# A change to a kernel

A Trainium2 kernel in raw Bass. Each change is traced through the code before it is run; then its result is given, and at the end why.

## The inputs

From the reference program:

~~~python
D_MODEL = 1024
BATCH = 1
SEQ = 256
DEPTH = 1
MLA_HEADS = 8
MLA_Q_RANK = 384
MLA_KV_RANK = 256
MLA_NOPE_DIM = 128
MLA_ROPE_DIM = 64
MLA_V_DIM = D_MODEL // MLA_HEADS
ROPE_THETA = 10000.0
Q_BLOCK = 128
DIL_GROUPS = ((128, 1), (512, 4), (2048, 16))
DIL_HEADS = 8
DIL_HEAD_DIM = D_MODEL // DIL_HEADS
N_DIL_HEADS = len(DIL_GROUPS) * DIL_HEADS
REL_BUCKETS = 32
REL_MAX_DIST = 1024
N_EXPERTS = 16
EC_CAPACITY_FACTOR = 2
D_FF_EXPERT = 2 * D_MODEL
N_BRANCHES = 2
NORM_EPS = 1e-6
NEG_INF = -1e30
COLS_DIL = len(DIL_GROUPS) * 3 * DIL_HEADS * DIL_HEAD_DIM
SPLIT_SIZES = (MLA_Q_RANK, MLA_KV_RANK, MLA_ROPE_DIM, COLS_DIL, N_BRANCHES * D_MODEL)
D_IN = sum(SPLIT_SIZES)
DEPTH_2 = 2
N_MIXERS = 2
N_SSD_LAYERS = (DEPTH_2 + N_MIXERS - 1) // N_MIXERS
N_LRU_LAYERS = DEPTH_2 // N_MIXERS
SSD_EXPAND = 2
SSD_D_INNER = SSD_EXPAND * D_MODEL
SSD_HEADDIM = 64
SSD_HEADS = SSD_D_INNER // SSD_HEADDIM
SSD_GROUPS = 4
SSD_HPG = SSD_HEADS // SSD_GROUPS
SSD_D_STATE = 128
def setup_inputs(seed=0):
    out = dict(first_inputs(seed))
    for name, value in second_inputs(seed + 1).items():
        if name != "x":
            out[name + "_2"] = value
    return out
def setup_inputs(seed=0):
    import zlib
    import numpy as np
    out = dict(_drawn_inputs(seed))
    spreads = {}
    factors = {'g_norm_mix': 6.433,
     'g_q_lat': 8.0,
     'g_kv_lat': 8.0,
     'g_norm_ffn': 3.61,
     'ssd_conv_b_2': 3.615,
     'lru_b_in_2': 2.698,
     'lru_conv_b_2': 2.911,
     'lru_b_gx_2': 26.328,
     'lru_b_ga_2': 46.653,
     'lru_b_out_2': 3.82,
     'ffn_conv_b_2': 4.27}
    for name, (base, spread) in spreads.items():
        noise = np.random.default_rng([zlib.crc32(name.encode()), seed]).standard_normal(out[name].shape)
        drawn = base * np.exp(spread * noise) if base else spread * noise
        out[name] = __import__('jax').numpy.asarray(drawn.astype(out[name].dtype))
    for name, factor in factors.items():
        out[name] = (out[name] * factor).astype(out[name].dtype)
    return out
~~~

## The kernel

This version passes the check below. Parts that the changes do not touch are left out, as marked.

~~~python
from contextlib import ExitStack
import concourse.bass as bass
from concourse import mybir
F32 = mybir.dt.float32
BF16 = mybir.dt.bfloat16
I32 = mybir.dt.int32
ALU = mybir.AluOpType
ACT = mybir.ActivationFunctionType
AX = mybir.AxisListType
P = 128
T = 256
TC = T // P
# ... lines 13 to 17 left out
HEADS, NOPE, ROPE = 8, 128, 64
GROUPS = 3
# ... lines 20 to 25 left out
BUCKETS = 32
BUCKET_IDS = [b for b in range(BUCKETS) if b != BUCKETS // 2]
N_BUCKETS = len(BUCKET_IDS)
BUCKET_STARTS = (15, 27, 50, 91, 166, 305, 559)
# ... lines 30 to 146 left out
A_TILES = early_tiles()
def proj_done(sems, used, t):
    name, j, _, is_last = A_TILES[t]
# ... lines 150 to 183 left out
NORM = norm_list()
# ... lines 185 to 205 left out
def program(nc, A, out):
    with ExitStack() as ctx:
# ... lines 208 to 220 left out
        tiny = sb("tiny", 720)
        zb = sb("zb", P, BF16)
        PS = ctx.enter_context(nc.psum_tensor("PS", [P, 8, 512], F32))
# ... lines 224 to 226 left out
        ident, ones, tri, after, rot = (cst(n) for n in ("ident", "ones", "tri", "after", "rot"))
        tri_ones = const[:, 128:384]
# ... lines 229 to 248 left out
        KG = (T, 64, 16)
        KC = sum(KG)
# ... lines 251 to 264 left out
        dist, delta = view(arena, S8 + 8 * T, 2, T), view(arena, S8 + 10 * T, 2, T)
# ... lines 266 to 271 left out
        bucket = view(arena, MISC + 2048, 2, KC)
        onehot = [view(arena, MISC + 2720 + 640 * i, 2, T + 64) for i in range(2)]
        fold_tmp = arena[:, MISC + 3360:MISC + 3360 + P]
        spread = arena[0:16, S4 + 7 * 1024:S4 + 7 * 1024 + 512]
        far_hot = view(arena, MISC + 1024, 4, T)
        far_bucket = arena[0:16, MISC + 7904:MISC + 8160]
        far_bias = arena[:, MISC + 8160:MISC + 8416]
        far = far_bias.rearrange("p (c j h) -> p c h j", c=TC, h=HEADS)
        table = arena[:, MISC + 4064:MISC + 4832]
        dmask = view(arena, MISC + 4832, 2, 512)
# ... lines 282 to 291 left out
        shift, shift16 = tiny[:, 120:121], tiny[:, 232:248]
        gi = tiny[:, 336:368]
# ... lines 294 to 317 left out
        rtok = tiny[:, 112:114]
# ... lines 319 to 330 left out
        w_ada, w_in = krows(A["w_ada"][0]), krows(A["w_in"][0])
        w_uq, w_ukv, w_out = krows(A["w_uq"][0]), krows(A["w_ukv"][0]), krows(A["w_out"][0])
        w_router = krows(A["w_router"][0])
        w_gate = A["w_gate"][0].rearrange("e (p k) n -> p e k n", k=KD)
        w_up = A["w_up"][0].rearrange("e (p k) n -> p e k n", k=KD)
        w_down = A["w_down"][0].rearrange("e (f p q) n -> p (e f) q n", p=P, q=4)
        ssd_w_in, ssd_w_out = krows(A["ssd_w_in_2"][0]), krows(A["ssd_w_out_2"][0])
        lru_w_in, lru_w_out = krows(A["lru_w_in_2"][0]), krows(A["lru_w_out_2"][0])
        lru_gx = A["lru_w_gx_2"][0].rearrange("h i j -> i h j")
        lru_ga = A["lru_w_ga_2"][0].rearrange("h i j -> i h j")
        def pt_count(a):
            return min(a, 8) + 2 * max(a - 8, 0)
        def row_piece(name, r0, tile, p, n):
            a = A[name]
            return rows[p:p + n, tile, :], bass.AP(a.tensor, a.offset + r0 * P, [[P, n], [1, P]])
        block = ctx.enter_context(nc.Block())
        @block.sync
        def _(sp):
            def load(name, j, dst, src):
                if ST.frees[name][j]:
                    sp.wait_ge(used, ST.frees[name][j])
                sp.dma_start(dst, src).then_inc(slot_in[ST.slots[name][j]], 16)
# ... lines 353 to 359 left out
            def load_dil(j):
                for half in range(2):
                    q, i = (2 * j + half) // 9, (2 * j + half) % 9
                    panel = 3 * (i // 2) + i % 2 if i < 6 else 3 * (i - 6) + 2
                    c = COL_DIL + panel * D + 256 * q
                    load("dil", j, at("dil", j, 8, 256, 2048 * half), w_in[:, :, c:c + 256])
            def small(dst, src):
                sp.dma_start(dst, src).then_inc(s["small_loaded"], 16)
            sp.dma_start(const[:, :], A["shape_const"]).then_inc(s["const_loaded"], 16)
            for piece in PIECES[:EARLY]:
                sp.dma_start(*row_piece(*piece)).then_inc(s["early_loaded"], 16)
# ... lines 371 to 376 stand in the diff
            for piece in PIECES[EARLY:]:
                small(*row_piece(*piece))
            small(dtb, bass.AP(A["ssd_dt_bias_2"].tensor, 0, [[0, P], [1, SSD_H]]))
            small(alog, bass.AP(A["ssd_a_log_2"].tensor, 0, [[0, P], [1, SSD_H]]))
            for hh in range(2):
                with nc.allow_non_contiguous_dma(reason="16 values a partition"):
                    sp.dma_start(dskip[64 * hh:64 * hh + 64, :],
                                  bass.AP(A["ssd_d_2"].tensor, hh, [[0, 64], [2, 16]])
                                  ).then_inc(s["small_loaded"], 16)
            with nc.allow_non_contiguous_dma(reason="16 values a row"):
                sp.dma_start(wr[:, :, 0:N_EXP], w_router).then_inc(s["router_in"], 16)
# ... lines 388 to 391 left out
            def expert_panel(e, j, r):
                si = MOE_SLOT[r]
                if j < 8:
                    src = (w_gate, w_up)[j // 4][:, bass.ds(e, 1), 2 * (j % 4):2 * (j % 4) + 2, :].rearrange("p o k n -> p (o k) n")
                    dst = slot(si, 2, 2048)
                else:
                    src = w_down[:, bass.ds(4 * e + j - 8, 1), :, :].rearrange("p o k n -> p (o k) n")
                    dst = slot(si, 4, D)
                sp.dma_start(dst, src).then_inc(slot_in[si], 16)
            for j in range(18):
# ... lines 402 to 404 left out
                if j == 13:
                    sp.wait_ge(s["s_read"], 12)
# ... lines 407 to 409 left out
            def last_panel(j, dst):
                sp.dma_start(dst, w_down[:, 4 * N_EXP - 4 + j, :, :]).then_inc(s["extra_in"], 16)
            p0 = ST.first["moe"]
            for q in range(1, RING_MOE):
                phys = MOE_SLOT[q]
                if q == RING_MOE - 1:
                    sp.wait_ge(s["mix_ready"], 8)
                    sp.wait_ge(s["lgt_ps"], 1)
                    last_panel(2, misc_panel)
                if phys < RING_A:
                    sp.wait_ge(used, ST.moe_frees[q])
                elif phys == 5:
                    sp.wait_ge(s["s_read"], 16)
                else:
                    sp.wait_ge(s["o_ps"], 16)
                    sp.wait_ge(s["oa_gated"], 1)
                expert_panel(0, q, q)
            sp.wait_ge(s["ss_ps"], NORM["ffn1"][0] + 1)
            sp.wait_ge(used, ST.pos["out"][1] + 1)
            last_panel(3, so_panel)
            with sp.Fori(0, 5) as i:
                for v in range(36):
                    sp.wait_ge(used, 36 * i + p0 + v + 1)
                    expert_panel(3 * i + (9 + v) // 12, (9 + v) % 12, v % RING_MOE)
            for q in range(N_PANELS - 3, N_PANELS - 2):
                sp.wait_ge(used, p0 + q - RING_MOE + 1)
# ... lines 436 to 446 left out
            def ffn_stream(name, layer):
                up, down = krows(A["ffn_w_up_2"][layer]), krows(A["ffn_w_down_2"][layer])
                q0 = ST.first[name]
                def part(i, j):
                    b, kind = 2 * i + j // 3, j % 3
                    if kind < 2:
                        sp.dma_start(slot(TAIL_SLOT[j], 8, 512), up[:, :, bass.ds(512 * b + kind * D_FF, 512)]
                                     ).then_inc(slot_in[TAIL_SLOT[j]], 16)
                    else:
                        sp.dma_start(slot(TAIL_SLOT[j], 4, D), down[:, bass.ds(4 * b - 4, 4), :]).then_inc(slot_in[TAIL_SLOT[j]], 16)
                for j in (0, 1, 3, 4, 5):
                    if ST.frees[name][j]:
                        sp.wait_ge(used, ST.frees[name][j])
                    part(0, j)
                with sp.Fori(1, 4) as i:
                    for j in range(6):
                        sp.wait_ge(used, q0 + 6 * i + j - 5)
                        part(i, j)
                sp.wait_ge(used, q0 + 19)
                sp.dma_start(slot(TAIL_SLOT[0], 4, D), down[:, 28:32, :]).then_inc(slot_in[TAIL_SLOT[0]], 16)
# ... lines 467 to 471 left out
            sp.dma_start(slot(g, NL, P, NL * P), lru_ga).then_inc(slot_in[g], 16)
# ... lines 473 to 475 left out
            ffn_stream("ffn1", 1)
            for i in range(4):
                half, c = i // 2, i % 2
                sp.wait_ge(s["out_ev"], i + 1)
                sp.dma_start(out[0, c * P:(c + 1) * P, 512 * half:512 * half + 512],
                             xout[:, c, 512 * half:512 * half + 512]).then_inc(s["out_stored"], 16)
            sp.wait_ge(s["out_stored"], 64)
        @block.gpsimd
        def _(pool):
# ... lines 485 to 492 left out
                if layer == 0:
                    pool.wait_ge(s["x_new"], 32)
                    pool.memset(pads[:, :, 0:3], 0.0).then_inc(s["pads_zero"], 1)
        @block.scalar
        def _(act):
# ... lines 498 to 506 stand in the diff
                              A["rel_bias"][:, 2 * HEADS:3 * HEADS]).then_inc(s["bias_in"], 16)
            def cols_copy(b, tiles):
                for t in tiles:
                    n = used_rows(t)
                    ins = act.activation(cols[:, P * t:P * t + n], PS[:, b, P * (t % 4):P * (t % 4) + n], ACT.Copy)
# ... lines 512 to 519 left out
            def squares(name, src, ready, dst=sq, bias_col=None):
                for p in range((NORM[name][1] + 1) // 2):
# ... lines 522 to 524 left out
                    n = min(2, NORM[name][1] - 2 * p)
# ... lines 526 to 533 left out
            def root(name):
                i, _, width, _ = NORM[name]
# ... lines 536 to 538 left out
                act.activation(stdt[:, :], PS[:, norm_bank(name), 0:T], ACT.Sqrt, bias=eps,
                               scale=1.0 / width).then_inc(s["std_ready"], 1)
            def norm_act(name, src, ready, first=(), bias_col=None):
                for sem, v in first:
                    act.wait_ge(s[sem], v)
                act.wait_ge(s["ss_ps"], NORM[name][0])
# ... lines 545 to 567 left out
            act.wait_ge(s["pos_done"], 1)
# ... lines 569 to 575 left out
            act.activation(far_bias.rearrange("p (i j h) -> p j i h", j=4, h=HEADS),
                           PS[:, 0:4, 0:64].rearrange("p j (i h) -> p j i h", h=HEADS), ACT.Copy
# ... lines 578 to 591 left out
            for h in range(HEADS):
# ... lines 593 to 601 left out
            def exps(a):
# ... lines 603 to 606 left out
                for c in range(TC):
# ... lines 608 to 611 left out
            def pt_copy(a):
                act.wait_ge(s["pt_ps"], a + 1)
                if a >= 2:
                    act.wait_ge(s["o_ps"], a - 1)
                if a < 8:
                    act.activation(probT[a % 2][:, 0:512], PS[:, 2 * (a % 2) + 1, :], ACT.Copy).then_inc(s["pt_ev"], 1)
                else:
                    for b in range(2):
                        act.activation(probT[a % 2][:, 512 * b:512 * b + 512], PS[:, 2 * (a % 2) + b, :],
                                       ACT.Copy).then_inc(s["pt_ev"], 1)
            for a in range(HEADS + 2):
                if a < HEADS:
                    exps(a)
                    evac(38 + a, gbT[:, a, :])
                if 1 <= a <= HEADS:
                    pt_copy(a - 1)
# ... lines 628 to 633 left out
            for q in range(4):
                a0 = 8 + 2 * q
                for i in range(18):
# ... lines 637 to 646 left out
                    if q and i == 0:
                        pt_copy(a0 - 2)
                    if q and i == 2:
                        pt_copy(a0 - 1)
                    if i == (14 if q < 3 else 13):
# ... lines 652 to 659 stand in the diff
            root("ffn1")
            act.activation(tiny[:, 119:120], eps, ACT.Exp)
            act.wait_ge(s["mod_ready"], 5)
            def h2_affine(k):
                act.wait_ge(s["h2_part"], k // 2 + 1)
# ... lines 665 to 674 left out
            for c in range(TC):
# ... lines 676 to 695 left out
            act.wait_ge(s["ss_ps"], NORM["final"][0])
# ... lines 697 to 707 left out
            act.wait_ge(s["rstd_ready"], NORM["mix_pre0"][0])
            act.activation(stdt[:, :], var, ACT.Sqrt, bias=eps, scale=1.0 / D).then_inc(s["std_ready"], 1)
# ... lines 710 to 728 left out
            def group_squares(g):
                act.wait_ge(s["ss_ps"], NORM[f"ssd{g}"][0])
# ... lines 731 to 750 left out
            def post_act(name, bias_col=None):
                b0, r = 0 if name == "mix_post0" else 4, POST.index(name)
                act.wait_ge(s["ss_ps"], NORM[name][0])
# ... lines 754 to 807 left out
            for h in range(NL):
                act.wait_ge(*tile_done(s, used, "lg_gate_ps", ["lru_g"], h))
                for half, (dst, b) in enumerate(((gx, "lru_b_gx_2"), (ga, "lru_b_ga_2"))):
                    act.activation(dst[:, h, :], PS[:, h % 4, T * half:T * half + T], ACT.Sigmoid,
# ... lines 812 to 825 left out
            ffn_act("ffn1", 1)
# ... lines 827 to 831 left out
            act.wait_ge(s["ss_ps"], NORM["ffn_post1"][0] + 1)
            act.wait_ge(s["rstd_ready"], NORM["ffn_post1"][0])
            act.activation(stdt[:, 0:2].rearrange("p (c o) -> p c o", o=1), PS[:, 4:6, 0:1], ACT.Sqrt, bias=eps,
                           scale=1.0 / D).then_inc(s["std_ready"], 1)
        @block.tensor
        def _(pe):
            def arrived(name, j):
                pe.wait_ge(slot_in[ST.slots[name][j]], ST.need[name][j])
            def tile(dst, pairs, last_sem=None, inc=1, norm=None):
                dsts = dst if isinstance(dst, list) else [dst]
                n = len(pairs) // len(dsts)
                for i, (l, r) in enumerate(pairs):
                    if norm:
                        pe.wait_ge(s["h_ready"], NORM[norm][3] + i + 1)
# ... lines 846 to 849 left out
            def square_sum(name, src):
                _, chunks, _, _ = NORM[name]
                for k in range(chunks):
                    if k % 2 == 0:
                        pe.wait_ge(s["sq_ready"], PIECE0[name] + k // 2 + 1)
                    mm = pe.matmul(PS[:, norm_bank(name), 0:T], ones, src[:, k, :], start=(k == 0),
                                   stop=(k == chunks - 1))
                mm.then_inc(s["ss_ps"], 1)
            def norm_pe(name):
                pe.wait_ge(s["std_ready"], NORM[name][0])
                square_sum(name, sq)
            def rows_turn(b, tiles):
                for t in tiles:
                    n = used_rows(t)
                    mm = pe.transpose(PS[:, b, P * (t % 4):P * (t % 4) + n], rows[0:n, t, :], ident[0:n, 0:n])
# ... lines 865 to 868 left out
            pe.wait_ge(s["x_loaded"], 32)
            for d in range(KD):
                for c in range(TC):
                    mm = pe.transpose(PS[:, 2 + d // 2, T * (d % 2) + P * c:T * (d % 2) + P * c + P],
                                      xtok[:, c, P * d:P * d + P], ident)
# ... lines 874 to 879 stand in the diff
                if jj == 0 and g:
                    pe.wait_ge(s["mod_ready"], 2 if g == 1 else 3)
                w = slot(ST.slots["ada"][j], 2, 2048)
                for kk in range(2):
                    k = 2 * jj + kk
# ... lines 885 to 888 left out
                mm.then_inc(used, ST.incs["ada"][j])
            def ada_turn(g):
                pe.wait_ge(s["ada_row"], g + 1)
                for n in range(4):
                    mm = pe.transpose(PS[:, 7, P * n:P * n + P], arow[:, P * n:P * n + P], ident)
# ... lines 894 to 906 stand in the diff
                if is_first:
                    arrived(name, j)
                if t >= 3:
                    pe.wait_ge(s["pj_ev"], t - 2)
                dsts = dst if isinstance(dst, list) else [dst]
# ... lines 912 to 918 left out
                else:
                    mm.then_inc(s["pj_ps"], 1)
            def pbank(t, n=T):
                return PS[:, 4 + t % 3, 0:n]
            w = slot(ST.slots["mla_in"][0], 8, Q_RANK)
# ... lines 924 to 930 stand in the diff
                        mm = pe.matmul(PS[:, m // 2, T * (m % 2):T * (m % 2) + T],
                                       spread[:, P * m:P * m + P], far_bucket, start=True, stop=True)
                        if m % 2:
                            mm.then_inc(s["far_ps"], 1)
            w = slot(ST.slots["mla_in"][1], 8, 320)
# ... lines 936 to 940 left out
            for i in range(2 * 4):
                for j in range(4):
                    r = slice(32 * j, 32 * j + 32)
                    mm = pe.matmul(PS[:, j, HEADS * i:HEADS * i + HEADS],
# ... lines 945 to 959 left out
            for k in range(2):
                pe.wait_ge(s["sq_ready"], PIECE0["lat_kv"] + 1)
                mm = pe.matmul(PS[:, 7, 0:T], ones, sq[:, 4 + k, :], start=(k == 0), stop=(k == 1))
# ... lines 963 to 992 left out
            for t in range(34, 38):
                gate_tile(t)
                if t == 34:
                    pe.wait_ge(s["small_loaded"], 16 * (len(PIECES) - EARLY + 4))
                    rows_turn(2, range(1, 4))
                    pe.wait_ge(s["std_ready"], 2)
                    rows_turn(3, range(4, N_TILES))
            def mla_scores(a):
                if a >= 2:
                    pe.wait_ge(s["p_exp"], 2 * a - 2)
                r = slice(64 * (a % 2), 64 * (a % 2) + 64)
                for c in range(TC):
                    q, dst = slice(P * c, P * c + P), PS[:, 2 * (a % 2), T * c:T * c + T]
# ... lines 1006 to 1008 left out
            def mla_turn(a):
# ... lines 1010 to 1012 left out
                for c in range(TC):
                    for kc in range(TC):
                        mm = pe.transpose(PS[:, 2 * (a % 2) + 1, T * kc + P * c:T * kc + P * c + P],
                                          prob[a % 2][:, c, P * kc:P * kc + P], ident)
                mm.then_inc(s["pt_ps"], 1)
            def mla_values(a):
                pe.wait_ge(s["pt_ev"], a + 1)
                for kc in range(TC):
# ... lines 1021 to 1027 left out
            pe.wait_ge(s["std_ready"], 3)
            for a in range(HEADS + 2):
                if a < HEADS:
                    mla_scores(a)
                    gate_tile(38 + a)
                if 1 <= a <= HEADS:
# ... lines 1034 to 1045 left out
            def dil_scores(a):
# ... lines 1047 to 1051 left out
                for c in range(TC):
                    b, q = 2 * (a % 2) + c, slice(P * c, P * c + P)
# ... lines 1054 to 1057 left out
            def dil_turn(a):
                pe.wait_ge(s["p_norm"], a + 1)
                b, p = 2 * (a % 2), prob[a % 2]
                for c in range(TC):
                    for kc in range(TC):
                        pe.transpose(PS[:, b, T * kc + P * c:T * kc + P * c + P], p[:, c, P * kc:P * kc + P], ident)
                    for g in range(2):
                        mm = pe.transpose(PS[:, b + 1, T * g + P * c:T * g + P * c + P],
                                          p[:, c, T + P * g:T + P * g + P], ident)
                mm.then_inc(s["pt_ps"], 1)
            def dil_values(a):
                pe.wait_ge(s["pt_ev"], pt_count(a + 1))
                h, pt, b = slice(P * (a % 2), P * (a % 2) + P), probT[a % 2], 2 * (a % 2)
                for kc in range(TC):
                    pe.matmul(PS[:, b, 0:T], dv[0][:, kc, h], pt[:, T * kc:T * kc + T],
                              start=(kc == 0), stop=False, skip_group_check=True)
                for g in (1, 2):
                    for c in range(TC):
# ... lines 1076 to 1079 left out
            for q in range(4):
                a0 = 8 + 2 * q
                for i in range(9):
# ... lines 1083 to 1085 left out
                    if i == 5:
                        pe.wait_ge(s["pj_ev"], DIL_0 + 18 * q + 12)
                        dil_scores(a0)
                        dil_scores(a0 + 1)
                    if q and i == 0:
                        dil_turn(a0 - 1)
                    if q and i == 1:
# ... lines 1093 to 1099 stand in the diff
                        if j is not None:
                            ada_rows(j)
                        if p // 2 == 4:
                            ada_turn(1)
                        if p // 2 == 9:
# ... lines 1105 to 1113 left out
            def last_rows(name, chunks, w, moving, incs, sums=True):
# ... lines 1115 to 1123 left out
                if sums:
                    pe.wait_ge(s["std_ready"], NORM[name][0])
                    pe.wait_ge(s["sq_added"], ADDED[name])
                    dst = PS[:, norm_bank(name), 0:T]
                    pe.matmul(dst, ones, sq[:, 0, :], start=True, stop=False, skip_group_check=True)
                    pe.wait_ge(s["sq_ready"], PIECE0[name] + 4)
                    pe.matmul(dst, ones, sq[:, 6, :], start=False, stop=False, skip_group_check=True)
                    pe.matmul(dst, ones, sq[:, 7, :], start=False, stop=True, skip_group_check=True
# ... lines 1132 to 1177 left out
            sums = PS[:, norm_bank("ffn1"), 0:T]
            pe.wait_ge(s["sq_added"], ADDED["ffn1"])
            pe.matmul(sums, ones, oaT[:, 0, :], start=True, stop=False, skip_group_check=True)
            router_part(3).then_inc(s["lgt_ps"], 1)
            pe.wait_ge(s["sq_ready"], PIECE0["ffn1"] + 4)
            for k in (6, 7):
                mm = pe.matmul(sums, ones, oaT[:, k, :], start=False, stop=(k == 7), skip_group_check=True)
            mm.then_inc(s["ss_ps"], 1)
            hr = NORM["ffn1"][3]
            def token_turn(b):
                for d in range(4):
                    k = 4 * (b % 2) + d
# ... lines 1190 to 1198 stand in the diff
            for c in range(TC):
                at = slice(N_EXP * c, N_EXP * c + N_EXP)
                pe.matmul(PS[:, 1, at], lgT[:, P * c:P * c + P], same_expert, start=True, stop=False)
                mm = pe.matmul(PS[:, 1, at], ones, shift16, start=False, stop=True)
            mm.then_inc(s["lg_ps"], 1)
            keep_busy(3)
            pe.wait_ge(s["aff_ready"], 1)
            for c in range(TC):
                mm = pe.transpose(PS[0:16, 2, P * c:P * c + P], aff[:, c, :], ident)
            mm.then_inc(s["aft_ps"], 1)
            keep_busy(2)
            for b in range(4):
                token_turn(b)
            keep_busy(8)
            pe.wait_ge(s["diag_ready"], 1)
            pe.matmul(PS[:, 1, :], ones[0:16, :], diag, start=True, stop=True).then_inc(s["selb_ps"], 1)
            pe.wait_ge(s["gi_in"], 2)
            for i in range(2):
                mm = pe.matmul(PS[:, 2, 256 + 16 * i:272 + 16 * i], top4[i], ident[0:16, 0:16], start=True, stop=True)
            mm.then_inc(s["gi_ps"], 1)
            keep_busy(2)
# ... lines 1220 to 1222 left out
            def expert(e, v0, rounds, first, last=False):
# ... lines 1224 to 1228 left out
                for d in range(KD):
                    for c in range(TC):
                        mm = pe.matmul(PS[:, 0, 32 * d:32 * d + 32], h2tok[:, c, P * d:P * d + P],
                                       sel[:, c, bass.ds(32 * e, 32)], start=(c == 0), stop=(c == 1))
                mm.then_inc(s["xg_ps"], 1)
                pe.wait_ge(s["xe_ev"], e + 1)
                for half in range(2):
                    for pi in range(4):
                        w = slot(panel(4 * half + pi), 2, 2048)
                        for k in range(2):
                            for f in range(4):
                                mm = pe.matmul(PS[32 * f:32 * f + 32, 1 + half, :],
# ... lines 1241 to 1245 left out
                for q in range(4):
                    mm = pe.transpose(PS[:, 3, P * q:P * q + P], hd[:, P * q:P * q + P], ident)
# ... lines 1248 to 1303 left out
            pe.wait_ge(s["std_ready"], NORM["final"][0])
# ... lines 1305 to 1346 left out
            for j in range(1, 6):
# ... lines 1348 to 1353 left out
                if j == 3:
# ... lines 1355 to 1359 left out
                    pe.matmul(PS[:, 7, 288:320], ones, da[:, 0, :], start=False, stop=True).then_inc(s["cs_ps"], 1)
# ... lines 1361 to 1404 left out
            pe.wait_ge(s["std_ready"], NORM["ssd1"][0] + 1)
# ... lines 1406 to 1429 left out
            def ffn_pe(name, layer, norm):
# ... lines 1431 to 1434 left out
                def up_block(i, fb, more):
                    for half in range(2):
# ... lines 1437 to 1451 left out
                        mm.then_inc(used, ST.incs[name][1] if not more and half else 1)
# ... lines 1453 to 1519 left out
            ffn_pe("ffn1", 1, "ffn_pre1")
            pe.wait_ge(s["m_ev"], 28)
            pe.wait_ge(s["sq_added"], ADDED["ffn_post1"])
            for k in (0, 6, 7):
                if k == 6:
                    pe.wait_ge(s["sq_ready"], PIECE0["ffn_post1"] + 4)
                for c in range(TC):
                    mm = pe.matmul(PS[:, 4 + c, 0:1], sq[:, k, P * c:P * c + P], ones[:, 0:1], start=(k == 0),
# ... lines 1528 to 1530 left out
            for half in range(2):
                pe.wait_ge(s["m_ev"], 28 + 4 * half)
                for c in range(TC):
                    for d in range(4):
                        mm = pe.transpose(PS[:, 2 * c + half, P * d:P * d + P],
                                          hT[:, 4 * half + d, P * c:P * c + P], ident)
                    mm.then_inc(s["out_ps"], 1)
        @block.vector
        def _(dve):
            counts = {}
            def link(sem, ins):
                counts[sem] = counts.get(sem, 0) + 1
                ins.then_inc(s[sem], 1)
                dve.wait_ge(s[sem], counts[sem])
# ... lines 1545 to 1548 left out
            def stt(o, i, a, j, f, g, **kw):
                return dve.scalar_tensor_tensor(out=o, in0=i, scalar=a, in1=j, op0=f, op1=g, **kw)
            def tt(o, a, b, f):
                return dve.tensor_tensor(o, a, b, f)
            def rms(name):
                i = NORM[name][0]
                dve.wait_ge(s["std_ready"], i + 1)
# ... lines 1556 to 1567 left out
            pc = "dve_chain"
            dve.wait_ge(s["const_loaded"], 16)
            dve.wait_ge(s["pos_loaded"], 16)
            link(pc, dve.tensor_copy(by_class_out(posk), by_class(posi)))
            link(pc, ts(ang, posk, freq, None, ALU.mult))
            link(pc, ts(turns, ang, 1.0 / TWO_PI, ROUND, ALU.mult, ALU.add))
            link(pc, ts(turns, turns, -ROUND, None, ALU.add))
            for part in (PI_1, PI_2, PI_3):
                link(pc, stt(ang, turns, -part, ang, ALU.mult, ALU.add))
            ts(ropet, ang, PI_LIM, -PI_LIM, ALU.min, ALU.max).then_inc(s["rope_ready"], 1)
            link(pc, ts(half_turn, ang, TWO_PI / 4, None, ALU.add))
            link(pc, ts(turns, half_turn, TWO_PI / 2, -TWO_PI, ALU.is_gt, ALU.mult))
            link(pc, tt(half_turn, half_turn, turns, ALU.add))
            ts(half_turn, half_turn, PI_LIM, -PI_LIM, ALU.min, ALU.max).then_inc(s["rope_ready"], 1)
            near = bucket[:, :, 0:T]
            link(pc, dve.tensor_scalar(posi2, posi, 12, None, ALU.arith_shift_right))
            link(pc, dve.tensor_copy(by_class_out(hi), by_class(posi2)))
            link(pc, dve.tensor_scalar(posi2, posi, 4095, None, ALU.bitwise_and))
            link(pc, dve.tensor_copy(by_class_out(lo), by_class(posi2)))
            for c in range(TC):
                for n, v in enumerate((hi, lo)):
                    link(pc, stt(fold_tmp, v[:, P * c:P * c + P], 1.0, ident, ALU.mult, ALU.mult,
                                 accum_out=qhl[:, 2 * c + n:2 * c + n + 1]))
            for c in range(TC):
                o = delta[:, c, :]
                link(pc, ts(o, hi, qhl[:, 2 * c:2 * c + 1], 4096.0, ALU.subtract, ALU.mult))
                link(pc, stt(o, lo, qhl[:, 2 * c + 1:2 * c + 2], o, ALU.subtract, ALU.add))
# ... lines 1595 to 1615 stand in the diff
                   ).then_inc(s["bias_hot"], 1)
            def bias_add(n, part=None):
                h0, u, b = 4 * (n // N_BUCKETS), n % 2, BUCKET_IDS[n % N_BUCKETS]
                if part != 1:
                    dve.wait_ge(s["bias_dve"], n)
                    if n < 2 * N_BUCKETS - 1:
                        bias_hot(n + 1)
                    dve.wait_ge(s["bias_hot"], n + 1)
                heads = range(h0, h0 + 4) if part is None else range(h0 + 2 * part, h0 + 2 * part + 2)
                at = 0
                for g in range(2):
                    for h in heads:
                        o, hot = bias[h][:, :, at:at + KG[g]], onehot[u][:, :, at:at + KG[g]]
                        c = b * GROUPS * HEADS + g * HEADS + h
                        value = table[:, c:c + 1]
                        if n % N_BUCKETS:
                            ins = stt(o, hot, value, o, ALU.mult, ALU.add)
                        elif g == 0:
                            ins = stt(o, hot, value, dmask[:, :, 0:T], ALU.mult, ALU.add)
# ... lines 1635 to 1639 left out
            def bias_fold(h0):
                dve.wait_ge(s["bias_dve"], N_BUCKETS * (h0 // 4 + 1))
                dve.wait_ge(s["far_ready"], 1)
                for h in range(h0, h0 + 4):
                    for c in range(TC):
                        third = far[:, c, h, :].rearrange("p (o j) -> p o j", o=1).broadcast_to([P, 8, 16])
                        ins = tt(bias[h][:, c, T + P:512].rearrange("p (b j) -> p b j", j=16),
                                 dmask[:, c, T + P:512].rearrange("p (b j) -> p b j", j=16), third, ALU.add)
                link("bias_fold", ins)
                for h in range(h0, h0 + 4):
                    ins = tt(bias[h][:, :, T + 64:T + P], bias[h][:, :, T:T + 64], dmask[:, :, T + 64:T + P], ALU.add)
                link("bias_fold", ins)
# ... lines 1652 to 1661 stand in the diff
                b0 = COL["b_ada"] + 16 * g
                tt(mod[:, 16 * g:16 * g + 16].rearrange("p (q n) -> p q n", n=4), src,
                   cols[:, b0:b0 + 16].rearrange("p (q n) -> p q n", n=4), ALU.add).then_inc(s["mod_ready"], 1)
            def gain(dst, g, at, done):
                dve.wait_ge(s["mod_ready"], done)
                stt(dst, mod[:, at:at + 8], 1.0, cols[:, COL[g]:COL[g] + 8], ALU.add, ALU.mult
                    ).then_inc(s["mod_ready"], 1)
            dve.wait_ge(s["cols_ready"], 1)
            modulation(0)
            gain(A1, "g_norm_mix", 8, 1)
            dve.wait_ge(s["mod_ready"], 2)
# ... lines 1673 to 1678 stand in the diff
                   ALU.is_equal).then_inc(s["far_hot"], 1)
            def norm_dve(name, src, dst, gain, wait=()):
                i, chunks, width, base = NORM[name]
                dve.wait_ge(s["h_ready"], base)
                for sem, v in wait:
                    dve.wait_ge(s[sem], v)
                rms(name)
                for k in range(chunks):
                    stt(dst(k), src(k), gain(k), rstd[:, :], ALU.mult, ALU.mult).then_inc(s["h_ready"], 1)
# ... lines 1688 to 1709 left out
            def max_part(a):
                p = prob[a % 2]
                dve.wait_ge(s["s_ps"], a + 1)
                if a < 8:
                    dve.tensor_reduce(mx[:, a % 2, :], PS[:, 2 * (a % 2), :].rearrange("p (c t) -> p c t", t=T), AX.X,
# ... lines 1715 to 1719 left out
                for c in range(TC):
                    ins = stt(p[:, c, :], PS[:, 2 * (a % 2) + c, :], DIL_SCALE, bias[a - 8][:, c, :], ALU.mult, ALU.add)
                ins.then_inc(s["s_read"], 1)
                dve.wait_ge(s["s_read"], a + 1)
                link("dve_chain", dve.tensor_reduce(mx[:, a % 2, :], p, AX.X, ALU.max))
                ts(nmx[:, a % 2, :], mx[:, a % 2, :], -1.0, None, ALU.mult).then_inc(s["nmx_ready"], 1)
            def norm_part(a):
# ... lines 1727 to 1730 left out
                for c in range(TC):
                    ins = ts(prob[a % 2][:, c, 0:w], prob[a % 2][:, c, 0:w], rden[:, a % 2, c:c + 1], None, ALU.mult)
                ins.then_inc(s["p_norm"], 1)
            for a in range(HEADS + 1):
                if a:
                    norm_part(a - 1)
                if a < HEADS:
# ... lines 1738 to 1757 left out
            for q in range(4):
                a0 = 8 + 2 * q
                max_part(a0)
                max_part(a0 + 1)
                norm_part(a0)
                norm_part(a0 + 1)
# ... lines 1764 to 1791 left out
            dve.wait_ge(s["h_ready"], NORM["ffn1"][3])
# ... lines 1793 to 1831 left out
            ts(sel[:, 0, :], PS[:, 1, :], token, None, ALU.is_equal).then_inc(s["sel_ready"], 1)
            ts(sel[:, 1, :], PS[:, 1, :], -128.0, token, ALU.add, ALU.is_equal).then_inc(s["sel_ready"], 1)
# ... lines 1834 to 1836 left out
            dve.memset(tiny[:, 118:119], 0.0).then_inc(s["hd_done"], 1)
# ... lines 1838 to 1855 left out
            def scale_input(name, scale):
                dve.wait_ge(s["h_ready"], NORM[name][3])
# ... lines 1858 to 1880 left out
            dve.wait_ge(s["ss_ps"], NORM["mix_pre0"][0] + 1)
            link("mix_tmp", tt(var, PS[:, norm_bank("mix_pre0"), 0:T], rstd[:, :], ALU.mult))
            tt(var, var, rstd[:, :], ALU.mult).then_inc(s["var_ready"], 1)
            dve.wait_ge(s["std_ready"], NORM["mix_pre0"][0] + 1)
            dve.reciprocal(rfin, stdt[:, :]).then_inc(s["rstd_ready"], 1)
            dve.wait_ge(s["rstd_ready"], NORM["mix_pre0"][0] + 1)
# ... lines 1887 to 1912 left out
            def dt_raw():
# ... lines 1914 to 1916 left out
                stt(dtz, dts, -1.0, dts, ALU.mult, ALU.min).then_inc(s["dt_ready"], 1)
# ... lines 1918 to 1958 left out
            def mask_cb(g):
                dve.wait_ge(s["cb_ps"], g + 1)
                tt(cb[:, g, 0:T], PS[:, 4 + g, 0:T], tri_ones, ALU.mult).then_inc(s["cb_ready"], 1)
# ... lines 1962 to 2035 left out
            def ffn_dve(name, layer):
                q0 = ST.first[name]
                wc, bc_ = COL["ffn_conv_w_2"] + 192 * layer, COL["ffn_conv_b_2"] + 64 * layer
                if layer == 0:
                    dve.memset(tiny[:, 118:119], 0.0).then_inc(s["conv_done"], 4)
                dve.wait_ge(s["pads_zero"], 5 + 5 * layer)
                raw_scale(f"ffn_pre{layer}", name, lambda n: fpad[n][:, 0, 2:2 + T], rstd[:, :])
                def conv_step(i, u):
                    if u < 8:
# ... lines 2045 to 2048 left out
                        for half in range(2):
# ... lines 2050 to 2059 left out
                            stt(o, src[:, 0:T], col(wc), o, ALU.mult, ALU.add
                                ).then_inc(s[("conv_g", "conv_done")[half]], 1)
# ... lines 2062 to 2076 left out
            stt(lam_b, lam, -1.0, lam, ALU.mult, ALU.max).then_inc(s["lam_ready"], 1)
# ... lines 2078 to 2094 left out
            for h0 in range(0, NL, LRU_GROUP):
                for h in range(h0, h0 + LRU_GROUP):
# ... lines 2097 to 2099 left out
                    stt(lt[:, h, :], ga[:, h, :], 1.0, lt[:, h, :], ALU.add, ALU.mult).then_inc(s["lb_chain"], 1)
# ... lines 2101 to 2111 left out
            dve.wait_ge(s["std_ready"], NORM["ffn_post1"][0] + 1)
            dve.reciprocal(rtok, stdt[:, 0:2]).then_inc(s["r_ready"], 1)
            dve.wait_ge(s["r_ready"], 1)
            for i in range(4):
                half, c = i // 2, i % 2
# ... lines 2117 to 2122 left out
def shape_constants():
# ... lines 2124 to 2150 left out
    for ch in range(2):
        q = 128 * ch + r
        near = np.abs(token[None, :] - token[q][:, None]) <= 64
# ... lines 2154 to 2184 left out
~~~

## The check

Each version is built for the chip and then run in the instruction-level simulator with its race detector on. The run must end, and the outputs must be finite and agree with the reference within bounds. A version can fail by a data race, a semaphore race, a deadlock, NaN or inf, wrong values, a read of memory that it has not written, or a refusal by the build. The simulator fills memory that was never written with NaN and refuses most reads of bytes that still belong to an earlier tile. The race detector takes semaphore waits and drains, with what follows from them, as order. Queue order serves between TensorE's matmuls and transposes, except in the row-tile case below; on another engine it does not order a compute instruction's write after an earlier compute instruction's read, whatever the distance. It also counts as data races, when nothing orders them, two engines on one PSUM bank and 32-partition quadrant, reads included; two matmuls from different row tiles of one tiling mode into one bank and quadrant; and two Pool instructions in which different Q7 cores both read or both write the same 16 partitions, the cores being counted from each operand's start partition. A wait on an engine's compute instruction covers its earlier compute instructions. Most reads of SBUF or PSUM bytes last written under another tensor's name are refused, padding included.

## Change 1, to the kernel above

~~~diff
--- before.py
+++ after.py
@@ -371,6 +371,9 @@
             for j in range(4):
                 load_ada(j)
             load("mla_in", 0, at("mla_in", 0, 8, Q_RANK), w_in[:, :, 0:Q_RANK])
+            sp.dma_start(dmask.rearrange("p a b -> p (a b)"), A["dil_mask"]).then_inc(s["bias_in"], 16)
+            sp.dma_start(table, bass.AP(A["rel_bias"].tensor, 0, [[0, P], [1, BUCKETS * GROUPS * HEADS]])
+                         ).then_inc(s["bias_in"], 16)
             load("mla_in", 1, at("mla_in", 1, 8, 320), w_in[:, :, COL_KV:COL_DIL])
             load_gates(0)
             load("uq", 0, at("uq", 0, 3, 768), w_uq[:, :, 0:768])
@@ -498,9 +501,6 @@
             act.dma_start(posi, bass.AP(A["positions"].tensor, 0, [[0, P], [1, T]])).then_inc(s["pos_loaded"], 16)
             for c in range(TC):
                 act.dma_start(xtok[:, c, :], A["x"][0, c * P:(c + 1) * P, :]).then_inc(s["x_loaded"], 16)
-            act.dma_start(dmask.rearrange("p a b -> p (a b)"), A["dil_mask"]).then_inc(s["bias_in"], 16)
-            act.dma_start(table, bass.AP(A["rel_bias"].tensor, 0, [[0, P], [1, BUCKETS * GROUPS * HEADS]])
-                          ).then_inc(s["bias_in"], 16)
             act.dma_start(spread, A["spread"]).then_inc(s["bias_in"], 16)
             for j in range(4):
                 act.dma_start(table4[32 * j:32 * j + 32, :],
@@ -652,8 +652,7 @@
                         exps(a0)
                     if i == (15 if q < 3 else 14):
                         exps(a0 + 1)
-                    if q == 3 and i == 16:
-                        pt_copy(a0)
+            pt_copy(14)
             pt_copy(15)
             act.wait_ge(s["x1_ps"], 1)
             squares("ffn1", x_piece, x_at(8), oaT)
@@ -874,6 +873,9 @@
                 if d % 2:
                     mm.then_inc(s["x_t"], 1)
             square_sum("mix1", sq)
+            def keep_busy(n, bank=3):
+                for _ in range(n):
+                    pe.matmul(PS[:, bank, 0:T], ones, tri_ones, start=True, stop=True)
             def ada_rows(j):
                 g, jj = j // 4, j % 4
                 arrived("ada", j)
@@ -894,13 +896,11 @@
                 mm.then_inc(s["ada_col"], 1)
             pe.wait_ge(s["cond_ready"], 1)
             for j in range(4):
-                if j == 3:
-                    pe.wait_ge(s["near_ready"], 1)
-                    for c in range(TC):
-                        mm = pe.transpose(PS[0:16, 2, P * c:P * c + P], bucket[:, c, T + 64:KC], ident)
-                    mm.then_inc(s["far_t"], 1)
                 ada_rows(j)
-            pe.wait_ge(s["std_ready"], 1)
+                if j == 0:
+                    pe.wait_ge(s["std_ready"], 1)
+                if 1 <= j < 3:
+                    keep_busy(4)
             ada_turn(0)
             def proj(t, dst, pairs, each=None):
                 name, j, is_first, is_last = A_TILES[t]
@@ -924,7 +924,12 @@
             for t in range(3):
                 proj(t, pbank(t), [(w[:, k, P * t:P * t + P], hT[:, k, :]) for k in range(KD)],
                      None if t else ("h1_act", "h1_dve"))
-                if t == 0:
+                if t == 1:
+                    pe.wait_ge(s["near_ready"], 1)
+                    for c in range(TC):
+                        mm = pe.transpose(PS[0:16, 2, P * c:P * c + P], bucket[:, c, T + 64:KC], ident)
+                    mm.then_inc(s["far_t"], 1)
+                if t == 2:
                     pe.wait_ge(s["far_bt"], 1)
                     pe.wait_ge(s["cols_ready"], 1)
                     for m in range(4):
@@ -1093,7 +1098,7 @@
                         dil_values(a0 - 2)
                     if q and i == 2:
                         dil_values(a0 - 1)
-                    if i == (8 if q < 3 else 7):
+                    if i == 8:
                         dil_turn(a0)
                     if p % 2:
                         j = ada_after(p // 2)
@@ -1190,9 +1195,6 @@
                     pe.wait_ge(s["h_ready"], hr + k + 1)
                     mm = pe.transpose(PS[:, 4 + b, P * d:P * d + P], hT[:, k, P * (b // 2):P * (b // 2) + P], ident)
                 mm.then_inc(s["h2t_ps"], 1)
-            def keep_busy(n):
-                for _ in range(n):
-                    pe.matmul(PS[:, 3, 0:T], ones, tri_ones, start=True, stop=True)
             pe.wait_ge(s["std_ready"], NORM["ffn1"][0] + 1)
             keep_busy(3)
             pe.wait_ge(s["lgt_ev"], 2)
@@ -1595,21 +1597,11 @@
             link(pc, stt(dist, delta, -1.0, delta, ALU.mult, ALU.max))
             link(pc, ts(delta, delta, 0.0, 16.0, ALU.is_gt, ALU.mult))
             link(pc, stt(near, dist, 8.0, delta, ALU.min, ALU.add))
+            def near_step(start):
+                link(pc, stt(near, dist, float(start), near, ALU.is_ge, ALU.add))
             rms("mix1")
             tt(sq, xT, rstd[:, :].rearrange("p (o t) -> p o t", o=1).broadcast_to([P, KD, T]),
                ALU.mult).then_inc(s["h_ready"], 1)
-            for start in BUCKET_STARTS:
-                link(pc, stt(near, dist, float(start), near, ALU.is_ge, ALU.add))
-            dve.memset(tiny[:, 118:119], 0.0).then_inc(s["pos_done"], 1)
-            dve.wait_ge(s["bias_in"], 112)
-            for c in range(TC):
-                for half in range(2):
-                    r = slice(64 * half, 64 * half + 64)
-                    dve.tensor_copy(bucket[r, c, T:T + 64], bucket[r, c, P * c + 64 * half:P * c + 64 * half + 64])
-                link(pc, stt(fold_tmp, dmask[:, c, T + P:512], 0.0, bucket[:, c, P * c:P * c + P], ALU.is_equal,
-                             ALU.mult))
-                link(pc, dve.tensor_reduce(bucket[:, c, T + 64:KC], fold_tmp.rearrange("p (b j) -> p j b", j=16),
-                                           AX.X, ALU.add))
             def bias_hot(n):
                 b = BUCKET_IDS[n % N_BUCKETS]
                 ts(onehot[n % 2], bucket[:, :, 0:T + 64], iota[:, b:b + 1], None, ALU.is_equal
@@ -1652,10 +1644,8 @@
                 for h in range(h0, h0 + 4):
                     ins = tt(bias[h][:, :, T:T + 64], bias[h][:, :, T:T + 64], dmask[:, :, T:T + 64], ALU.add)
                 link("bias_fold", ins)
-            dve.memset(tiny[:, 119:120], 0.0).then_inc(s["near_ready"], 1)
-            bias_hot(0)
-            dve.wait_ge(s["far_t"], 1)
-            dve.tensor_copy(far_bucket, PS[0:16, 2, 0:T]).then_inc(s["far_bt"], 1)
+            for start in BUCKET_STARTS[:4]:
+                near_step(start)
             def modulation(g):
                 dve.wait_ge(s["ada_col"], g + 1)
                 src = PS[:, 7, :].rearrange("p (n q r) -> p q n r", n=4, r=32)[:, :, :, 0]
@@ -1673,6 +1663,22 @@
             for k in range(1, KD, 2):
                 ts(by_class_out(hT[:, k, :]), by_class(sq[:, k, :]), A1[:, k:k + 1], mod[:, k:k + 1], ALU.mult,
                    ALU.add).then_inc(s["h1_dve"], 1)
+            for start in BUCKET_STARTS[4:]:
+                near_step(start)
+            dve.memset(tiny[:, 118:119], 0.0).then_inc(s["pos_done"], 1)
+            dve.wait_ge(s["bias_in"], 112)
+            for c in range(TC):
+                for half in range(2):
+                    r = slice(64 * half, 64 * half + 64)
+                    dve.tensor_copy(bucket[r, c, T:T + 64], bucket[r, c, P * c + 64 * half:P * c + 64 * half + 64])
+                link(pc, stt(fold_tmp, dmask[:, c, T + P:512], 0.0, bucket[:, c, P * c:P * c + P], ALU.is_equal,
+                             ALU.mult))
+                link(pc, dve.tensor_reduce(bucket[:, c, T + 64:KC], fold_tmp.rearrange("p (b j) -> p j b", j=16),
+                                           AX.X, ALU.add))
+            dve.memset(tiny[:, 119:120], 0.0).then_inc(s["near_ready"], 1)
+            bias_hot(0)
+            dve.wait_ge(s["far_t"], 1)
+            dve.tensor_copy(far_bucket, PS[0:16, 2, 0:T]).then_inc(s["far_bt"], 1)
             for i in range(2):
                 dve.wait_ge(s["far_ps"], i + 1)
                 ts(far_hot[:, 2 * i:2 * i + 2, :], PS[:, i, :].rearrange("p (m t) -> p m t", t=T), bucket_row, None,
~~~

### Trace

1. Hunks in order.
 - SP: the dmask and table loads are issued after mla_in 0, each adding 16 to bias_in. ACT's start loses the same two.
 - ACT, dilated loop: pt_copy(14) moves from q=3, i=16 to after the loop, before pt_copy(15).
 - PE: keep_busy is defined earlier with bank=3.
 - PE, ada loop: the far_t transposes leave, the std_ready wait moves to after row 0, and keep_busy(4) runs after rows 1 and 2.
 - PE, mla_in 0 loop: the far_t transposes (bank 2) go after t=1, and the spread matmuls (banks 0, 1) move from t=0 to t=2.
 - PE: dil_turn(a0) is at i=8 for every q. The old keep_busy definition is removed.
 - DVE: near_step is defined. Four steps run before modulation(0). Three steps, pos_done, the bucket fold, near_ready, bias_hot(0) and the far_bucket copy run after the h1_dve writes.

2. bias_in total. SP gives 16 + 16. ACT gives 16 for spread and 4 x 16 for table4. The sum is 32 + 16 + 64 = 112, and the DVE wait is `dve.wait_ge(s["bias_in"], 112)`. Could increments from two queues meet a smaller wait ambiguously? The only printed wait is the full total. The Trainium skill's DMA page ("Why a DMA increments its semaphore by 16 and not by 1") says only the full count means landed; 112 is every DMA's full count. Closed.

3. Can SP get stuck before those two loads? The earlier entries are const, the early pieces, four ada loads and mla_in 0. At most they wait on `used`, which ada_rows raises, and ada_rows does not wait on bias_in in the printed lines. The destinations dmask (MISC+4832, 1024 words) and table (768 words) were also written without a wait before. Their first printed readers are DVE's fold after 112 and bias_add later. Closed.

4. DVE chain. near is written by `link(pc, stt(near, dist, 8.0, delta, ...))`. Steps 15, 27, 50, 91 follow, each linked, then 166, 305, 559. All seven starts are covered once, in the same order. link counts in issue order and waits for its own count, so moving calls keeps each wait exact. The final step is waited before the tensor_copy into bucket[T:T+64]. The following linked stt sits on the same engine, and a wait on it covers the two copies. tensor_reduce writes T+64:KC and is waited before near_ready. The values match.

5. Does dist survive until the last three steps? It lies at S8+8T. Among the writes newly placed before its last read are mod, A1 and hT by DVE, plus ACT's h1 half. A load or ACT write into S8 gated by something else would be exposed; those lines (353 to 359, 545 to 567) are left out. No printed line writes S8 in that interval.

6. Wait cycle among PE, DVE and ACT.
 - PE: rows 0 to 3, ada_turn(0), then tile 0 after h1_act and h1_dve, tile 1, near_ready, far_t, tile 2, far_bt and the far matmuls.
 - DVE: ada_col 1, mod_ready 2, h1_dve, near steps, pos_done, bias_in 112, near_ready, bias_hot, far_t, far_bt, far_ps.
 - near_ready needs nothing from tile 1 or 2. far_t needs near_ready only. far_bt needs far_t. far_ps needs far_bt and cols_ready.
 Tiles 0, 1 and 2 skip the pj_ev wait, since `if t >= 3` guards it. The order is acyclic on these two engines.

7. ACT has `act.wait_ge(s["pos_done"], 1)`, and DVE now gives pos_done after ada_col 1. Could ACT sit at that wait while owing the ada row copy or cols_ready? The wait stands after 23 omitted lines and before the far_bias evacuation. What matters is that ada_row 1 and cols_ready are given earlier; the work before it is hidden. The affine half h1_act is not needed for pos_done, because DVE's path does not wait on it. If ACT also evacuates early projections after the wait, PE's first pj_ev need is at tile 3, past far_t. Nothing printed closes a cycle.

8. std_ready 1 moves from before ada_turn(0) to after ada_rows(0). It comes from root("mix1") on ACT, whose ss_ps comes from `square_sum("mix1", sq)`, already issued. No new dependency on row 1 appears. It still precedes ada_turn(0), so any protection of bank 7 remains.

9. keep_busy in bank 3. The operands are ones and tri_ones, from const, already used by square_sum (ones) and covered by the const load. The output is 256 fp32 columns, within one bank, with K=128, and nobody reads it. Who else uses bank 3 then? The x transposes put d=2, 3 in bank 2 + d//2 = 3. Their readers must be finished. square_sum waits for all of sq, so the squares and whatever they depended on are done. If the squares read xT, the PSUM copies are done too. The evacuation lines are omitted, so this rests on that dependence; no printed line shows a DVE copy of bank 3 after the squares.

10. Could the early cols_copy be reading bank 3? PE waits `cols_ready` before the far matmuls, which write banks 0 and 1 (m // 2 for m in 0..3). That is consistent with early rows sitting in one of those banks, though the rows_turn call is hidden. The later rows_turn(3, ...) is much later, in PE order, and so is the far_bias matmul into bank 3.

11. Bank 2. far_t writes PS[0:16, 2, 0:256], DVE reads it into far_bucket, and PE waits far_bt at t=2. far_bias matmuls into banks 0 to 3 follow in PE order, after that wait. Projection tiles 0, 1, 2 use banks 4, 5, 6, so none meets bank 2. Closed.

12. Lifetime of spread, at S4+7168 for 512 words, now read at t=2. Its matmuls precede every mla_in 1 tile on PE. If that region is the tail of slot 5, the next load into it is an `expert_panel` that waits `s_read` 16, which is raised after these matmuls. PE completes matmuls in program order per the Trainium skill's TensorE page, so that count covers the read. The slot table itself is omitted.

13. Dilated tail, q=3, a0=14. PE: dil_values(12) at i=1, dil_scores(14) and (15) at i=5, dil_turn(14) at i=8 needing p_norm 15. ACT: exps(14) at i=13, exps(15) at i=14, evacuations 15 to 17, then pt_copy(14). DVE: max 14, max 15, norm 14, norm 15. PE tiles 16 and 17 need only evacuations, which ACT does not hold behind pt_ps 15. It is looser than before, not tighter.

14. bias_hot(0) still precedes the first bias_add, which waits `bias_hot` n+1 = 1. far_hot still waits far_ps i+1 before reading banks 0 and 1. Program order of the writers holds.

15. Weighing. Counts, values, wait graph and banks hold on the printed lines. The riskiest new access is keep_busy writing bank 3 after ada row 1. It is closed by square_sum's sq_ready waits as far as the printed code shows, with the x evacuation hidden. The second is dist staying live longer, with pos_done still behind its last read. The forecast is a pass, with residual chance mainly for a data race.

Verdict before the run: it passes the check (chance of passing: 77 in 100).

### Result

The version passed the check.

## Why change 1 passed

A near version failed with a data race:

~~~text
PsumBankConflict: PSUM bank conflict (core 0): Activation READ(PS) and the earlier PE WRITE(PS) both use PSUM bank 3, partitions 0-31, and nothing orders them: the earlier instruction is PE instruction #1362 and engine Activation is only synchronized with PE instructions through #1359.
Prior Instruction I-3621 :  PE Matmult out=[dt.float32@PS_set+1536:[[4096, 128], [1, 256]]] in=[dt.float32@const_set+128:[[916, 128], [1, 256]], dt.float32@const_set+256:[[916, 128], [1, 128]]] start_tensor_calc=True stop_tensor_calc=True tile_size=(128, 128) tile_position=(0, 0) 
[cut]
~~~

From that version to this one:

~~~diff
--- before.py
+++ after.py
@@ -1196,4 +1196,5 @@
                     mm = pe.transpose(PS[:, 4 + b, P * d:P * d + P], hT[:, k, P * (b // 2):P * (b // 2) + P], ident)
                 mm.then_inc(s["h2t_ps"], 1)
+            pe.wait_ge(s["std_ready"], NORM["ffn1"][0] + 1)
             keep_busy(3)
             pe.wait_ge(s["lgt_ev"], 2)
~~~

The change reuses `keep_busy` early and removes its old definition just before its late use. Both uses write PSUM bank 3, which ACT may still be reading at the late one.

At the late site the closing line is `pe.wait_ge(s["std_ready"], NORM["ffn1"][0] + 1)`, kept directly before `keep_busy(3)`. `root("ffn1")` reads `PS[:, norm_bank(name), 0:T]` and then increments `std_ready`, so PE writes only after that read.

The near version lacks this wait. Its message names a PE matmul of 256 columns at PS+1536, which is 3 x 512, bank 3. Its operands are const+128 (256 wide, `tri_ones`) and a 128-wide block at const+256, the operand shape of `keep_busy`. ACT is synchronized through #1359 and the matmul is #1362. That fits the third busy matmul after the `ss_ps` one. The added wait is met only by the increment of `root("ffn1")`, and with it the race is gone, so the ACT reader is that instruction or one before it; `root("ffn1")` fits, though `norm_bank` is not printed.

The rule is in the check, and the Trainium skill's PSUM page calls such a pair a collision. At the early site, `pe.wait_ge(s["std_ready"], 1)` sits after row 0, before the first `keep_busy(4)`, and orders ACT's `root("mix1")` read in the same way. Whether that sum also lies in bank 3 is not printed, and removing that early wait was not run.

On a chip. No chip run of this version is shown, and a pass in the simulator leaves that open.

The trace in hindsight. The forecast was right, but the trace closed the main risk only in part. Step 9 asks about bank 3 for the early matmuls alone. No step tests the late `keep_busy(3)`, whose preceding wait is what the near version lacks.

Step 15 says bank 3 "is closed by square_sum's sq_ready waits as far as the printed code shows". Those waits do not cover `root("mix1")`, which reads its sum later; if that sum lies in bank 3, which is not printed, it is `std_ready` 1, waited before the first busy matmul, that covers it. Step 8 credits that wait only with bank 7.

The other counts hold: 112 for `bias_in`, seven bucket starts, `pt_ps` 15 and `o_ps` 13. Steps 5, 7, 9, 10 and 12 rested on left-out lines; the pass settles those doubts for the simulator only.

To carry over. When dummy matmuls into a fixed PSUM bank are added or their helper is moved, check at each call site that PE has waited for the last read of that bank by another engine, including the square root that reads a norm's sum.
